# A change to a kernel

A Trainium2 kernel in raw Bass. Each change is traced through the code before it is run; then its result is given, and at the end why.

## The inputs

From the reference program:

~~~python
D_MODEL = 1024
BATCH = 1
SEQ = 512
DEPTH = 1
DEC_BATCH = 8
DEC_SEQ = 1
PAST_LEN = 4096
PAGE_SIZE = 128
N_HEADS_A = 4
DK_A = 128
DV_A = 256
MLSTM_CHUNK = 128
D_B = 1024
N_GROUPS_B = 4
DG_B = D_B // N_GROUPS_B
CHUNK_B = 128
D_FF = 2816
CONV_W = 3
EPS = 1e-6
P_IN = 2 * N_HEADS_A * DK_A + 2 * N_HEADS_A * DV_A + 2 * N_HEADS_A + 2 * D_B + 2 * D_MODEL
kernel_name = "hybrid_mlstm_gmlp_convffn_step"
_drawn_inputs = setup_inputs
def setup_inputs(seed: int = 0) -> dict:
    key = jax.random.key(seed)
    ks = jax.random.split(key, 24)
    nrm = jax.random.normal
    f32 = jnp.float32
    inp = {}
    inp['x_prompt'] = nrm(ks[0], (BATCH, SEQ, D_MODEL), f32)
    inp['x_sample'] = nrm(ks[1], (DEC_BATCH, DEC_SEQ, D_MODEL), f32)
    inp['state_mlstm_C'] = 0.5 * nrm(ks[2], (DEPTH, DEC_BATCH, N_HEADS_A, DV_A, DK_A), f32)
    inp['state_mlstm_n'] = 0.5 * nrm(ks[3], (DEPTH, DEC_BATCH, N_HEADS_A, DK_A), f32)
    inp['state_mlstm_m'] = nrm(ks[4], (DEPTH, DEC_BATCH, N_HEADS_A), f32)
    inp['state_ffn_conv'] = nrm(ks[5], (DEPTH, DEC_BATCH, CONV_W - 1, 2 * D_FF), f32)
    inp['w_in'] = nrm(ks[6], (DEPTH, D_MODEL, P_IN), f32) * D_MODEL ** -0.5
    inp['b_igate'] = -1.0 + 0.1 * nrm(ks[7], (DEPTH, N_HEADS_A), f32)
    inp['b_fgate'] = 3.0 + 0.1 * nrm(ks[8], (DEPTH, N_HEADS_A), f32)
    inp['g_norm1'] = 1.0 + 0.05 * nrm(ks[9], (DEPTH, D_MODEL), f32)
    inp['g_vnorm'] = 1.0 + 0.05 * nrm(ks[10], (DEPTH, D_B), f32)
    inp['w_spatial'] = 0.5 * nrm(ks[11], (DEPTH, N_GROUPS_B, CHUNK_B, CHUNK_B), f32) * CHUNK_B ** -0.5
    inp['b_spatial'] = 1.0 + 0.1 * nrm(ks[12], (DEPTH, N_GROUPS_B, CHUNK_B), f32)
    inp['w_branch_a'] = nrm(ks[13], (DEPTH, N_HEADS_A * DV_A, D_MODEL), f32) * (N_HEADS_A * DV_A) ** -0.5
    inp['w_branch_b'] = nrm(ks[14], (DEPTH, D_B, D_MODEL), f32) * D_B ** -0.5
    inp['w_out'] = nrm(ks[15], (DEPTH, D_MODEL, D_MODEL), f32) * D_MODEL ** -0.5
    inp['g_norm2'] = 1.0 + 0.05 * nrm(ks[16], (DEPTH, D_MODEL), f32)
    inp['w_up'] = nrm(ks[17], (DEPTH, D_MODEL, 2 * D_FF), f32) * D_MODEL ** -0.5
    inp['conv_w'] = nrm(ks[18], (DEPTH, CONV_W, 2 * D_FF), f32) * CONV_W ** -0.5
    inp['conv_b'] = 0.02 * nrm(ks[19], (DEPTH, 2 * D_FF), f32)
    inp['w_down'] = nrm(ks[20], (DEPTH, D_FF, D_MODEL), f32) * D_FF ** -0.5
    inp['g_final'] = 1.0 + 0.05 * nrm(ks[21], (D_MODEL,), f32)
    return inp
def setup_inputs(seed=0):
    import zlib
    import numpy as np
    out = dict(_drawn_inputs(seed))
    spreads = {}
    factors = {'conv_b': 4.364}
    for name, (base, spread) in spreads.items():
        noise = np.random.default_rng([zlib.crc32(name.encode()), seed]).standard_normal(out[name].shape)
        drawn = base * np.exp(spread * noise) if base else spread * noise
        out[name] = __import__('jax').numpy.asarray(drawn.astype(out[name].dtype))
    for name, factor in factors.items():
        out[name] = (out[name] * factor).astype(out[name].dtype)
    return out
~~~

## The kernel

This version passes the check below. Parts that the changes do not touch are left out, as marked.

~~~python
from contextlib import ExitStack
import concourse.bass as bass
from concourse import mybir
F32 = mybir.dt.float32
F32R = mybir.dt.float32r
ALU = mybir.AluOpType
ACT = mybir.ActivationFunctionType
AX_X = mybir.AxisListType.X
P = 128
D_MODEL, SEQ, NB = 1024, 512, 8
NH, DK, DV = 4, 128, 256
NG, D_FF, CONV_W = 4, 2816, 3
EPS = 1e-6
TOK = SEQ + NB
HALF = TOK // 2
KT = D_MODEL // P
NC = SEQ // P
FT = D_FF // P
# ... lines 19 to 26 left out
S_V = S_K + NH
S_O = S_V + 8
S_BY = S_O + 8
S_AY = S_BY + 16
S_WO = S_AY + 16
S_UP = S_WO + 8
S_DN = S_UP + 2 * FT
DN_CUTS = (0, 8, 15, 22)
N_SLOTS = S_DN + 3 * KT
PARTS = (slice(0, 280), slice(280, TOK))
Y_DVE = (5, 6)
CH = 120
XN_AT = ((), (), (), (), (0, 1), (2, 3), (4, 5), (6, 7))
# ... lines 40 to 45 stand in the diff
class At:
    def __init__(self, c, i=None, s=0):
        self.c, self.i, self.s = c, i, s
    def __call__(self, extra=0):
        return self.c + extra if self.i is None else self.i * self.s + (self.c + extra)
    def half(self, extra=0):
        return self.c // 2 + extra if self.i is None else self.i * (self.s // 2) + (self.c // 2 + extra)
    def plus(self, k):
        return At(self.c + k, self.i, self.s)
def hybrid_layer(nc, ins, outs):
    with ExitStack() as ctx:
# ... lines 57 to 59 left out
        assert fence is not None
        def at(name, shape, offset, dt=F32):
            return nc.alloc_sbuf_tensor_at(name, shape, dt, offset=base + offset)
        def sb(name, shape, dt=F32):
            return ctx.enter_context(nc.sbuf_tensor(name, shape, dt))
        def sem(name):
            return ctx.enter_context(nc.semaphore(name))
        XB = KT * TOK * 4
        xh = at("xh", [P, KT, TOK], 0, F32R)
        xl = at("xl", [P, KT, TOK], XB, F32R)
# ... lines 70 to 80 left out
        mh = at("mh", [P, KT, TOK], 2 * XB, F32R)
        ml = at("ml", [P, KT, TOK], 3 * XB, F32R)
# ... lines 83 to 92 left out
        hah = at("hah", [P, KT, TOK], 4 * XB, F32R)
        hal = at("hal", [P, KT, TOK], 5 * XB, F32R)
# ... lines 95 to 109 left out
        M0 = 6 * XB
        x0 = at("x0", [P, KT, TOK], M0)
        c_ring = at("c_ring", [P, 4, KT, DK], M0)
        merged = at("merged", [P, KT, TOK], M0)
        x1 = at("x1", [P, KT, TOK], M0)
        Q0 = 7 * XB
        qT = at("qT", [P, NH, TOK], Q0)
        k_tok = at("k_tok", [P, NC, NH, DK], Q0 + 8320)
        v_tok = at("v_tok", [P, NC, NH, DVA], Q0 + 16512)
        sd = at("sd", [P, NH, NC, P], Q0 + 32960)
        G0 = Q0 + 16512
# ... lines 121 to 125 left out
        g3 = at("g3", [P, SEQ], G0 + 10336)
        lfe = at("lfe", [NH, TOK], G0 + 12384)
        nmm = at("nmm", [NH, SEQ], G0 + 14464)
        ghi = at("ghi", [32 + NH, TOK], G0 + 14464)
# ... lines 130 to 135 stand in the diff
        raw = [raw_pair[:, t, :] for t in range(2)]
        whi = [at(f"whi{t}", [P, KT * P], R0 + 8192 + 4096 * t, F32R) for t in range(2)]
        wlo = [at(f"wlo{t}", [P, KT * P], R0 + 16384 + 4096 * t, F32R) for t in range(2)]
        assert R0 + 24576 == ARENA
# ... lines 140 to 144 left out
        assert sp_place is not None
# ... lines 146 to 151 left out
        assert ftmp_place is not None
        ftmp = [nc.alloc_sbuf_tensor_at(f"ftmp{t}", [P, TOK], F32, offset=ftmp_at + 2080 * t) for t in range(2)]
        rbcf = ftmp[0]
        rows = [at("row0", [P, ROWB], 4 * XB), at("row1", [P, ROWB], 4 * XB + 4160), row2,
# ... lines 156 to 158 left out
        assert stage is not None
        def st(name, shape, offset):
            return nc.alloc_sbuf_tensor_at(name, shape, F32, offset=stage_at + offset)
        acct = st("acct", [P, NC, P], 0)
        sqt = st("sqt", [P, NC, P], 2048)
        vst = [st(f"vst{t}", [P, NC, P], 2048 * t) for t in range(2)]
        wq = st("wq", [P, SEQ], 0)
        kv = st("kv", [P, KT, DK], 0)
        hn = [st(f"hn{t}", [P, DV], 1024 * t) for t in range(2)]
        sc = st("sc", [P, NB, 4 * NH], 4096)
        wv = st("wv", [P, NB, KT], 4608)
        wvq = st("wvq", [P, NB, KT], 4864)
        def spare(name, offset):
            return nc.alloc_sbuf_tensor_at(name, [P, P], F32, offset=sp_at + offset)
# ... lines 173 to 178 stand in the diff
        w00 = sb("w00", [P, NG])
        gb = sb("gb", [NH, 2])
        eps = sb("eps", [P, 1])
        unused = sb("unused", [P, 1])
# ... lines 183 to 199 left out
        nd = sb("nd", [P, 2, 3])
        out_ps = [ctx.enter_context(nc.psum_tensor(f"out{t}", [P, 2, 512], F32)) for t in range(2)]
        trp = [ctx.enter_context(nc.psum_tensor(f"trp{t}", [P, NC, P], F32)) for t in range(2)]
        aux = ctx.enter_context(nc.psum_tensor("aux", [P, 2, 512], F32))
# ... lines 204 to 209 stand in the diff
            return slice(W_CUTS[q] * P, W_CUTS[q + 1] * P)
        scratch = nc.dram_tensor("scratch", (NB, ROW), F32).ap()
        maxima = nc.dram_tensor("maxima", (NH, SEQ), F32).ap()
        s_x = [sem(f"x_loaded{k}") for k in range(KT)]
# ... lines 214 to 235 left out
        s_xh = sem("x_hi")
        s_xn = sem("x_lo")
        w_loaded = [sem(f"w_loaded{t}") for t in range(2)]
        w_hi = sem("w_hi")
        w_lo = sem("w_lo")
        done = sem("slots_done")
        evac = [sem(f"bank_emptied{t}") for t in range(2)]
# ... lines 243 to 279 left out
        s_unit = sem("unit_products_done")
        s_st = sem("state_ready")
        s_rd = sem("unit_denominator")
        s_ht = sem("unit_transposed")
        s_p = sem("ha_product")
        s_hah = sem("ha_hi")
        s_hal = sem("ha_lo")
        s_ms = sem("merged_sum")
# ... lines 288 to 293 stand in the diff
        s_acc = sem("norm2_sums")
        s_ss2 = sem("norm2_broadcast")
        s_std2 = sem("norm2_std")
        s_ffl = sem("ffn_consts_loaded")
        s_scv = sem("sample_conv_ready")
# ... lines 299 to 325 left out
        def evacuated(eng, n):
            eng.wait_ge(evac[n.c % 2], n.half(2))
        block = ctx.enter_context(nc.Block())
        @block.sync
        def _(sp):
            def load(n, src, width=KT * P):
                p = n.c % 2
                if n.c >= 2:
                    sp.wait_ge(w_lo, n(-1))
                sp.dma_start(raw[p][:, 0:width], src).then_inc(w_loaded[p], 16)
            def load_slots(first, last):
                with sp.Fori(0, (last - first) // 2) as i:
                    for t in range(2):
                        n = At(first + t, i, 2)
                        load(n, wp[n()])
                if (last - first) % 2:
                    load(At(last - 1), wp[last - 1])
            wp = ins["w_slots"]
            def first_load(q):
                sp.dma_start(raw_pair[:, :, piece(q)], wp[1:3, :, piece(q)].rearrange("t p c -> p t c")).then_inc(s_fw[q], 16)
            def load_x(k):
                sp.dma_start(x0[:, k, :], ins["x_all"][:, k, :]).then_inc(s_x[k], 16)
            sp.dma_start(gains[:, :, :], ins["gains"]).then_inc(s_g, 16)
# ... lines 349 to 352 left out
            for t in range(2):
                sp.dma_start(raw[t][:, piece(2)], wp[1 + t][:, piece(2)]).then_inc(w_loaded[t], 16)
            for k in range(5, KT):
                load_x(k)
            sp.dma_start(gb[:, :], ins["gate_b"]).then_inc(s_const, 16)
            load(At(S_GATE), wp[0])
            load_slots(3, S_K)
            sp.wait_ge(s_xn, KT)
            for b in range(4):
                sp.dma_start(c_ring[:, b, :, :], ins["C_state"][b]).then_inc(s_cl[b], 16)
                load(At(S_K + b), wp[S_K + b])
            load_slots(S_V, S_O)
            sp.wait_ge(s_scr, 16)
            sp.dma_start(sc[:, :, :], scratch[:, ROWB:ROW].unsqueeze(0).broadcast_to([P, NB, 4 * NH])).then_inc(s_scal, 16)
            def load_row(b):
                sp.dma_start(rows[b % 4][:, :], scratch[b:b + 1, 0:ROWB].broadcast_to([P, ROWB])).then_inc(s_bc[b % 4], 16)
            for b in range(3):
                load_row(b)
                load(At(S_O + b), wp[S_O + b])
            sp.wait_ge(tr_done, B_UNIT)
            load_row(3)
            load(At(S_O + 3), wp[S_O + 3])
            for b in range(NB):
                t = b % 4
                sp.wait_ge(s_cn, b + 2)
                sp.dma_start(outs["C_sample"][b], c_ring[:, t, :, :]).then_inc(s_cs[t], 16)
                load(At(S_O + 4 + b), wp[S_O + 4 + b])
                if b + 4 < NB:
# ... lines 381 to 387 stand in the diff
                    load(At(S_DN + s, i, 6), ins["w_dn"][i * 2 + s // 3, :, a * P:b * P], (b - a) * P)
            def store_y(a, j0, j1):
                sp.dma_start(outs["y"][:, j0:j1, PARTS[a]], y[:, j0:j1, PARTS[a]]).then_inc(s_yout, 16)
            sp.wait_ge(s_y, Y_DVE[0])
            store_y(0, 0, Y_DVE[0])
            sp.wait_ge(s_yp, KT - Y_DVE[0])
            store_y(0, Y_DVE[0], KT)
            for j0, j1 in ((0, 1), (1, 3), (3, 5), (5, Y_DVE[1])):
                sp.wait_ge(s_y, Y_DVE[0] + j1)
                store_y(1, j0, j1)
            sp.wait_ge(s_yout, 16 * 8)
        @block.scalar
        def _(act):
            def A(out, in_, func=ACT.Copy, **kw_):
                return act.activation(out, in_, func, **kw_)
            def split(n, width=KT * P):
                p = n.c % 2
                act.wait_ge(w_loaded[p], n.half(1) * 16)
                if n.c >= 2:
                    act.wait_ge(done, n())
                A(whi[p][:, 0:width], raw[p][:, 0:width]).then_inc(w_hi, 1)
            def ready(n):
                act.wait_ge(done, n(2))
            def apart():
                act.wait_ge(done, 1)
            def both(t):
                return t.rearrange("p (a b) -> p a b", a=2)
            def out2(n):
                return out_ps[n.c % 2][:, :, 0:HALF]
# ... lines 417 to 420 left out
            for k in range(3):
                act.dma_start(x0[:, k, :], ins["x_all"][:, k, :]).then_inc(s_x[k], 16)
            act.wait_ge(s_init, 1)
            table_of_sqrt()
            def first_hi(t, q):
                if q < 2:
                    act.wait_ge(s_fw[q], 16)
                else:
                    act.wait_ge(w_loaded[t], 16)
                A(whi[t][:, piece(q)], raw[t][:, piece(q)]).then_inc(s_fh if q < 2 else w_hi, 1)
# ... lines 431 to 437 left out
            for k in range(KT):
                if k == 4:
                    act.wait_ge(w_loaded[0], 32)
                    act.wait_ge(done, At(S_GATE)())
                    A(gate_cols(whi[0]), gate_cols(raw[0])).then_inc(w_hi, 1)
                    A(both(ftmp[0][:, :]), out2(At(S_FIRST))).then_inc(evac[0], 1)
# ... lines 444 to 446 left out
            A(both(ftmp[1][:, :]), out2(At(S_FIRST + 1))).then_inc(evac[1], 1)
            act.wait_ge(s_ss1, 1)
            act.wait_ge(s_init, 1)
            A(both(rbc1[:, :]), aux[:, :, 0:HALF], ACT.Sqrt, bias=eps[:, :], scale=1.0 / D_MODEL).then_inc(s_std, 1)
            ready(At(S_GATE))
            A(both(glo[:, :]), out_ps[0][GW:GW + 32 + NH, :, 0:HALF])
            A(both(ghi[:, :]), out_ps[0][0:32 + NH, :, 0:HALF]).then_inc(evac[0], 1)
            def normed_hi(k):
                act.wait_ge(s_xr, k + 1)
                A(xh[:, k, :], x0[:, k, :], scale=gains[:, 0, k:k + 1]).then_inc(s_xh, 1)
            def vb_gelu(j):
# ... lines 458 to 463 left out
                A(ftmp[j % 2][:, :], ftmp[j % 2][:, :], ACT.Gelu_apprx_tanh).then_inc(s_vbg, 1)
# ... lines 465 to 481 left out
            def q_step(j):
# ... lines 483 to 485 left out
                A(both(qT[:, j, :]), out2(n)).then_inc(evac[n.c % 2], 1)
# ... lines 487 to 493 left out
            def u_step(i, t, first=False):
# ... lines 495 to 504 left out
                A(both(ftmp[t][:, :]), out2(n), ACT.Gelu_apprx_tanh).then_inc(evac[n.c % 2], 1)
                apart()
                act.wait_ge(s_hbp, i * 2 + (t + 1))
                A(hbh[:, j, 0:SEQ], ftmp[t][:, 0:SEQ]).then_inc(s_hbh, 1)
# ... lines 509 to 529 left out
            for h in range(NH):
# ... lines 531 to 540 left out
                A(both(ftmp[h % 2][:, :]), out2(n), scale=DK ** -0.5).then_inc(evac[n.c % 2], 1)
# ... lines 542 to 546 left out
            def v_step(i, t, first=False):
# ... lines 548 to 557 left out
                A(both(ftmp[t][:, :]), out2(n)).then_inc(evac[n.c % 2], 1)
# ... lines 559 to 569 left out
            def o_step(i, t):
# ... lines 571 to 581 left out
                A(both(so[:, b, :]), out2(n), ACT.Sigmoid).then_inc(evac[n.c % 2], 1)
            with act.Fori(0, 2) as i:
# ... lines 584 to 586 left out
            A(hah[:, :, SEQ:TOK], so[:, :, SEQ:TOK]).then_inc(s_hah, 1)
            with act.Fori(0, NC) as c:
                for t in range(4):
# ... lines 590 to 593 left out
                    split(n.plus(2))
                    if t % 2 == 0:
                        ready(n)
                        if t == 0:
                            act.wait_ge(s_hal, 1)
                        A(both(ftmp[t // 2][:, :]), out2(n), ACT.Sigmoid).then_inc(evac[n.c % 2], 1)
                    apart()
# ... lines 601 to 614 stand in the diff
                    split(n.plus(2))
                    apart()
                    act.wait_ge(s_x1, i * 2 + (t + 1))
                    A(x2h[:, i * 2 + t, :], x1[:, i * 2 + t, :], scale=gains[:, 2, bass.ds(i * 2 + t, 1)]).then_inc(s_x2h, 1)
            def up_step(i, first=False, last=False):
                for t in range(2):
                    width = (DN_CUTS[t + 1] - DN_CUTS[t]) * P if last else KT * P
                    n = At(S_UP + t, i, 2)
                    if first and t == 0:
                        act.wait_ge(s_ss2, 1)
                        A(both(rbc2[:, :]), aux[:, :, 0:HALF], ACT.Sqrt, bias=eps[:, :], scale=1.0 / D_MODEL)\
                            .then_inc(s_std2, 1)
                    split(n.plus(2), width)
                    apart()
# ... lines 629 to 642 left out
            def split_last():
                n = At(N_SLOTS - 1)
                act.wait_ge(w_loaded[n.c % 2], n.half(1) * 16)
                act.wait_ge(s_nc, 2 * FT)
                A(whi_last[:, :], raw[n.c % 2][:, 0:LAST]).then_inc(s_wh, 1)
# ... lines 648 to 687 left out
            A(nd[0:CH, 0, 0:2], out_ps[S_DN % 2][0:CH, :, 0], ACT.Sqrt, bias=eps[0:CH, :], scale=1.0 / D_MODEL).then_inc(s_stdf, 1)
# ... lines 689 to 695 left out
        def _(dve):
            TT, TS, STT = dve.tensor_tensor, dve.tensor_scalar, dve.scalar_tensor_tensor
            def low(n, width=KT * P):
                p = n.c % 2
                dve.wait_ge(w_hi, n(1))
                TT(wlo[p][:, 0:width], raw[p][:, 0:width], whi[p][:, 0:width].bitcast(F32), ALU.subtract)\
                    .then_inc(w_lo, 1)
            def ready(n):
                dve.wait_ge(done, n(2))
            def both(t):
                return t.rearrange("p (a b) -> p a b", a=2)
            def out2(n):
                return out_ps[n.c % 2][:, :, 0:HALF]
            dve.memset(eps[:, :], EPS).then_inc(done, 1)
            dve.memset(mrun[:, :], 0.0).then_inc(s_init, 1)
            dve.memset(ones[:, :], 1.0).then_inc(evac[0], 1)
            dve.memset(nd[:, :, :], 0.0).then_inc(evac[1], 1)
# ... lines 713 to 715 left out
            def first_low(t, q):
                if q < 2:
                    dve.wait_ge(s_fh, 2 * q + t + 1)
                else:
                    dve.wait_ge(w_hi, t + 1)
                TT(wlo[t][:, piece(q)], raw[t][:, piece(q)], whi[t][:, piece(q)].bitcast(F32), ALU.subtract)\
                    .then_inc(s_fl if q < 2 else w_lo, 1)
            dve.wait_ge(s_g, 16)
            for k in range(KT):
                dve.wait_ge(s_xuh, k + 1)
                STT(xul[:, k, :], x0[:, k, :], gains[:, 0, k:k + 1], xuh[:, k, :].bitcast(F32),
                    ALU.mult, ALU.subtract).then_inc(s_xu, 1)
# ... lines 728 to 732 left out
            for k in range(2, KT):
                if k == 4:
                    dve.wait_ge(w_hi, At(S_GATE)(1))
                    TT(gate_cols(whi[0], 1), gate_cols(raw[0]), gate_cols(whi[0]).bitcast(F32), ALU.subtract)\
                        .then_inc(w_lo, 1)
# ... lines 738 to 745 left out
            def normed_low(k):
                dve.wait_ge(s_xh, k + 1)
                STT(xl[:, k, :], x0[:, k, :], gains[:, 0, k:k + 1], xh[:, k, :].bitcast(F32),
                    ALU.mult, ALU.subtract).then_inc(s_xn, 1)
            def scaled_vb(j):
# ... lines 751 to 754 left out
                TT(both(ftmp[j % 2][:, :]), out2(n), both(rbc1[:, :]), ALU.mult).then_inc(evac[n.c % 2], 1)
# ... lines 756 to 786 left out
            def gate_outputs():
# ... lines 788 to 791 left out
                last = mmax[:, :].rearrange("h (c t) -> h c t", c=NC)[:, :, P - 1]
# ... lines 793 to 840 left out
            def v_stage(i, t):
                cols = bass.ds(i * 2 * P + t * P, P) if not isinstance(i, int) else slice((i * 2 + t) * P, (i * 2 + t + 1) * P)
# ... lines 843 to 845 left out
            def u_step(i, t, last=False):
# ... lines 847 to 860 left out
                TT(hbl[:, j, 0:SEQ], ftmp[t][:, 0:SEQ], hbh[:, j, 0:SEQ].bitcast(F32), ALU.subtract).then_inc(s_hbl, 1)
# ... lines 862 to 882 left out
            TT(hbl[:, :, SEQ:TOK], us[:, :, :], hbh[:, :, SEQ:TOK].bitcast(F32), ALU.subtract).then_inc(s_hbl, 1)
# ... lines 884 to 977 left out
            TT(hal[:, :, SEQ:TOK], so[:, :, SEQ:TOK], hah[:, :, SEQ:TOK].bitcast(F32), ALU.subtract).then_inc(s_hal, 1)
            with dve.Fori(0, NC) as c:
                for t in range(4):
# ... lines 981 to 988 left out
                    dve.wait_ge(s_unit, c * 4 + (t + 1))
                    STT(state[:, t, :], state[:, t, :], decay[:, c, t:t + 1], aux[:, 0, 0:DVA], ALU.mult, ALU.add)\
                        .then_inc(s_st, 1)
                    low(n.plus(2))
                    dve.wait_ge(s_ht, c * 4 + (t + 1))
                    part = (slice(None), slice(2 * t, 2 * t + 2), bass.ds(c * P, P))
                    TT(so[part], so[part], aux[:, 1, 0:DV].rearrange("p (a b) -> p a b", a=2), ALU.mult).then_inc(s_p, 1)
                    if t % 2 == 1:
                        ready(n)
                        evacuated(dve, n.plus(-1))
                        for r in range(4):
                            dve.wait_ge(s_cs[r], 32)
                        TT(both(merged[:, c * 2 + t // 2, :]), both(ftmp[t // 2][:, :]), out2(n), ALU.mult)\
# ... lines 1002 to 1018 stand in the diff
                    n = At(S_WO + t, i, 2)
                    j = i * 2 + t
                    ready(n)
                    TT(both(x1[:, j, :]), out2(n), both(xres[:, j, :]), ALU.add).then_inc(evac[n.c % 2], 1)
                    dve.drain()
                    dve.nop().then_inc(s_x1, 1)
                    low(n.plus(2))
                    dve.wait_ge(s_x2h, i * 2 + (t + 1))
                    STT(x2l[:, j, :], x1[:, j, :], gains[:, 2, bass.ds(j, 1)], x2h[:, j, :].bitcast(F32),
                        ALU.mult, ALU.subtract).then_inc(s_x2, 1)
            def hidden_low(i):
                dve.wait_ge(s_ah, i + 1)
                TT(actl[:, i, :], silu[:, :], acth[:, i, :].bitcast(F32), ALU.subtract).then_inc(s_al, 1)
            def up_step(i, first=False, last=False):
                for t in range(2):
# ... lines 1034 to 1045 left out
                    TT(both(up[t][:, 2:2 + TOK]), out2(n), both(rbc2[:, :]), ALU.mult).then_inc(evac[n.c % 2], 1)
# ... lines 1047 to 1071 left out
            def dn_tile(i, t, last=False):
# ... lines 1073 to 1078 left out
                dve.wait_ge(done, At(S_DN + 3 * t + 2, i, 6)(2))
                bank = (S_DN + t) % 2
                o = out_ps[bank][:, :, 0:HALF]
                TT(both(x1[:, j, :]), o, both(x1[:, j, :]), ALU.add).then_inc(evac[bank], 1)
# ... lines 1083 to 1085 left out
                TT(acc[:, :], acc[:, :], sqa[:, :], ALU.add).then_inc(s_accf, 1)
# ... lines 1087 to 1109 left out
            TT(sqa[:, PARTS[0]], sqa[:, PARTS[0]], acc[:, PARTS[0]], ALU.add).then_inc(s_sqs, 1)
# ... lines 1111 to 1118 left out
        def _(pool):
# ... lines 1120 to 1129 left out
            pool.wait_ge(done, At(S_VB + 2)(2))
# ... lines 1131 to 1133 left out
            pool.dma_start(ws[:, :, :], ins["w_sT"]).then_inc(s_ws, 16)
            pool.dma_start(gvrow[:, :], ins["g_vrow"].broadcast_to([P, D_MODEL])).then_inc(s_cp, 16)
            pool.dma_start(bs[:, :, :].rearrange("p g t -> p (g t)"), ins["b_s"].broadcast_to([P, NG * P])).then_inc(s_cp, 16)
            pool.dma_start(w00[:, :], ins["w_s00"].broadcast_to([P, NG])).then_inc(s_cp, 16)
# ... lines 1138 to 1140 left out
            def squares(jt, t):
                pool.wait_ge(tre[t], jt.half(2))
# ... lines 1143 to 1158 left out
            pool.tensor_tensor(acct[:, :, :], acct[:, :, :], sqt[:, :, :], ALU.add).then_inc(s_vss, 1)
# ... lines 1160 to 1164 left out
            pool.dma_start(n_s[:, :], ins["n_state"]).then_inc(s_ss, 16)
            pool.dma_start(srt[:, 2, :], ins["m_state"]).then_inc(s_ss, 16)
# ... lines 1167 to 1187 left out
            def stage_unit(c, t, first=False):
                if not (first and t < 2):
                    pool.wait_ge(s_unit, c * 4 + (t - 1))
                span = bass.ds(c * P, P) if not isinstance(c, int) else slice(c * P, (c + 1) * P)
                pool.tensor_copy(sds[t % 2][:, :], sd[:, t, c, :])
                pool.tensor_copy(qs[t % 2][:, :], qT[:, t, span])
                pool.tensor_tensor(kw[t % 2][:, :], k_tok[:, c, t, :], wlast[:, c, t:t + 1].broadcast_to([P, P]), ALU.mult)\
                    .then_inc(s_stg, 1)
            for t in range(4):
                stage_unit(0, t, True)
# ... lines 1198 to 1207 stand in the diff
            pool.wait_ge(s_ffl, 32)
            pool.dma_start(outs["conv_old"], cst[:, :, 1, :]).then_inc(s_out, 16)
            wb = lambda k: cwb[:, :, k:k + 1].broadcast_to([P, 2 * FT, NB])
            pool.tensor_tensor(sconv[:, :, :], cst[:, :, 0, :], wb(0), ALU.mult)
            pool.tensor_tensor(sct[:, :, :], cst[:, :, 1, :], wb(1), ALU.mult)
            pool.drain()
            pool.tensor_tensor(sconv[:, :, :], sconv[:, :, :], wb(3), ALU.add)
            pool.drain()
            pool.tensor_tensor(sconv[:, :, :], sconv[:, :, :], sct[:, :, :], ALU.add).then_inc(s_scv, 1)
            pool.memset(acc[:, :], 0.0)
            pool.drain()
            for j in range(KT):
# ... lines 1220 to 1222 left out
                pool.tensor_tensor(acc[:, :], acc[:, :], sqa[:, :], ALU.add)
                pool.drain()
            pool.nop().then_inc(s_acc, 1)
            with pool.Fori(0, FT) as i:
# ... lines 1227 to 1240 left out
        def _(pe):
            def MM(*a, **k):
                return pe.matmul(*a, **k)
            def tile(n, hi, lo, k0=0, nk=KT, bank=None, use=None, start=True, stop=True, mid=None, mid_at=3, each=None, end=None):
                p = n.c % 2
                pe.wait_ge(w_lo, n(1))
                if start:
                    pe.wait_ge(evac[p if bank is None else bank], n.half(1) if use is None else use)
                o = out_ps[p if bank is None else bank]
                for k in range(nk):
                    if each is not None:
                        pe.wait_ge(each, k + 1)
                    w = slice(k * P, (k + 1) * P)
                    for wt, x in ((whi[p], hi), (whi[p], lo), (wlo[p], hi)):
                        for a in range(2):
                            m = MM(o[:, a, 0:HALF], wt[:, w], x[:, k0 + k, a * HALF:(a + 1) * HALF],
                                   start=start and k == 0 and wt is whi[p] and x is hi,
                                   stop=stop and k == nk - 1 and wt is wlo[p])
                    if k == mid_at and mid is not None:
                        mid()
                m.then_inc(done, 1)
                if end is not None:
                    end()
            def transposes(b, evn, vb=None):
# ... lines 1265 to 1268 left out
                pe.wait_ge(tre[b.c % 2], b.half(1))
# ... lines 1270 to 1279 left out
            pe.wait_ge(evac[0], 1)
            for _ in range(WARM):
                MM(aux[:, 0, 0:P], ones[:, :], ones[:, :], start=True, stop=True)
            def first_pair():
                def part(t, k, wt, x):
# ... lines 1285 to 1293 left out
                for t in range(2):
                    pe.wait_ge(evac[t], 1)
# ... lines 1296 to 1306 left out
                for t in range(2):
# ... lines 1308 to 1312 left out
                    m.then_inc(done, 1)
            def gate_tile():
                pe.wait_ge(w_lo, At(S_GATE)(1))
                pe.wait_ge(evac[0], At(S_GATE).half(1))
# ... lines 1317 to 1323 left out
                m.then_inc(done, 1)
# ... lines 1325 to 1331 left out
            def v_sums():
                pe.wait_ge(s_ssm, 1)
                MM(aux[:, 1, 80:88], ones[:, :], cq[:, :], start=True, stop=True).then_inc(s_ssk, 1)
# ... lines 1335 to 1338 left out
            def spatial(i, t):
                b = At(B_SP + t, i, 2)
                pe.wait_ge(s_vst, i * 2 + (t + 1))
                pe.wait_ge(tre[t], b.half(1))
# ... lines 1343 to 1345 left out
            def gate_columns():
# ... lines 1347 to 1351 left out
                MM(aux[0:NB, 1, 68:72], lf[:, SEQ:TOK], ident[0:NH, 0:NH], start=True, stop=True).then_inc(s_gcd, 1)
# ... lines 1353 to 1388 left out
            def unit_products(c, t, first=False):
                b = At(B_UNIT + t, c, 4)
                pe.wait_ge(s_stg, c * 4 + (t + 1))
                pe.wait_ge(tre[t % 2], b.half(1))
                pe.wait_ge(s_st, c * 4 + (t + 1))
                num = trp[t % 2][:, :, :].rearrange("p a b -> p (a b)")[:, 0:DVA]
                if not first:
                    MM(num, qs[t % 2][:, :], state[:, t, :], start=True, stop=False)
                MM(num, sds[t % 2][:, :], v_tok[:, c, t, :], start=first, stop=True).then_inc(s_num, 1)
                MM(aux[:, 0, 0:DVA], kw[t % 2][:, :], v_tok[:, c, t, :], start=True, stop=True).then_inc(s_unit, 1)
            def unit_transposes(c, t):
                b = At(B_UNIT + t, c, 4)
                pe.wait_ge(tre[t % 2], b.half(2))
# ... lines 1402 to 1405 left out
            def by_tile(c, t, first=False):
                xs = (xh, xl) if t % 2 == 0 else (hbh, hbl)
                tile(At(S_BY + t, c, 4), *xs, mid_at=1, mid=lambda: unit_products(c, t, first),
                     end=lambda: unit_transposes(c, t))
            for t in range(4):
                by_tile(0, t, True)
# ... lines 1412 to 1421 stand in the diff
                for t in range(2):
                    tile(At(S_WO + t, i, 2), mh, ml)
            def norm_sums(ready, count, signal):
                pe.wait_ge(ready, count)
                for a in range(2):
                    m = MM(aux[:, a, 0:HALF], ones[:, :], acc[:, a * HALF:(a + 1) * HALF], start=True, stop=True)
# ... lines 1428 to 1430 left out
            with pe.Fori(1, FT) as i:
                for t in range(2):
                    tile(At(S_UP + t, i, 2), x2h, x2l)
            def dn_pair(i, first=False, count=6):
                for s in range(count):
                    t, q = s // 3, s % 3
                    bank = (S_DN + t) % 2
                    n = At(S_DN + s, i, 6)
# ... lines 1439 to 1442 left out
            def first_sums():
                pe.wait_ge(s_sqs, 1)
                MM(aux[:, 0, PARTS[0]], ones[:, :], sqa[:, PARTS[0]], start=True, stop=True).then_inc(s_ssf, 1)
            def last_tile():
                c = N_SLOTS - 3
                bank = (S_DN + 1) % 2
                pe.wait_ge(evac[bank], At(S_DN + 1, 3, 2).half(1))
                for a, h in enumerate(PARTS):
                    for q in range(3):
                        if a == 0 and q < 2:
                            pe.wait_ge(w_lo, c + q + 1)
# ... lines 1454 to 1491 left out
def kernel(**inputs):
# ... lines 1493 to 1500 left out
    q0, k0, v0, o0 = 0, hk, 2 * hk, 2 * hk + hv
# ... lines 1502 to 1516 left out
    x_all = np.concatenate([a["x_prompt"][0], a["x_sample"][:, 0]], axis=0).T.reshape(KT, P, TOK)
    cols = lambda v: v.reshape(KT, P).T
# ... lines 1519 to 1532 left out
    feed, ins, outs = {}, {}, {}
    for name, v in arrays.items():
        v = np.ascontiguousarray(v)
        feed[f"in_{name}"] = v
        ins[name] = nc.dram_tensor(f"in_{name}", v.shape, mybir.dt.from_np(v.dtype), kind="ExternalInput").ap()
    for name, shape in _OUTS.items():
        outs[name] = nc.dram_tensor(f"out_{name}", shape, F32, kind="ExternalOutput").ap()
# ... lines 1540 to 1555 left out
~~~

## The check

Each version is built for the chip and then run in the instruction-level simulator with its race detector on. The run must end, and the outputs must be finite and agree with the reference within bounds. A version can fail by a data race, a semaphore race, a deadlock, NaN or inf, wrong values, a read of memory that it has not written, or a refusal by the build. The simulator fills memory that was never written with NaN and refuses most reads of bytes that still belong to an earlier tile.

## Change 1, to the kernel above

~~~diff
--- before.py
+++ after.py
@@ -40,6 +40,8 @@
 WARM = 10
 GW = 64
 W_CUTS = (0, 2, 4, 8)
+PLAIN = 4
+HW = KT * P // 2
 B_VB, B_SP, B_K, B_V, B_UNIT = 0, 8, 16, 20, 28
 ROWB = 2 * NH * DK
 ROW = ROWB + 4 * NH
@@ -130,6 +132,11 @@
         glo = at("glo", [32 + NH, TOK], G0 + 12384)
         assert Q0 + 41152 <= 165952
         xres = at("xres", [P, KT, TOK], Q0)
+        th = at("th", [P, 4, KT // 2, HALF], Q0, F32R)
+        tl = at("tl", [P, 4, KT // 2, HALF], Q0 + XB, F32R)
+        tf = at("tf", [P, 4, KT // 2, HALF], Q0 + XB)
+        wsum = at("wsum", [P, 4, HW], Q0 + 41152)
+        assert Q0 + 41152 + 16 * HW <= 165952
         acth = at("acth", [P, FT, TOK], Q0, F32R)
         R0 = 165952
         raw_pair = at("raw_pair", [P, 2, KT * P], R0)
@@ -173,6 +180,7 @@
         sds = [spare(f"sds{t}", 512 * t) for t in range(2)]
         qs = [spare(f"qs{t}", 1024 + 512 * t) for t in range(2)]
         kw = [spare(f"kw{t}", 2048 + 512 * t) for t in range(2)]
+        gtmp = st("gtmp", [P, 4, HALF], 0)
         acc = st("acc", [P, TOK], 0)
         sqa = st("sqa", [P, TOK], 2080)
         gains = sb("gains", [P, 4, KT])
@@ -204,6 +212,20 @@
         scale_copy = trp[0][:, :, :].rearrange("p a b -> p (a b)")[:, 0:2 * CH]
         def gate_cols(t, part=0):
             return t[:, :].rearrange("p (k m) -> p k m", k=KT)[:, :, part * GW:(part + 1) * GW]
+        class Pair:
+            def __init__(self, q):
+                self.q = q
+                self.n = [At(S_AY + 2 * PLAIN + 4 * q + t) for t in range(4)]
+                self.t0, self.t1 = self.n[0].c % 2, self.n[1].c % 2
+                self.j = PLAIN + 2 * q
+                self.a, self.d = (out_ps[self.t0][:, r, 0:HALF] for r in range(2))
+                self.b, self.c = (out_ps[self.t1][:, r, 0:HALF] for r in range(2))
+                r0, r1 = raw[self.t0], raw[self.t1]
+                self.a11, self.a12, self.a21, self.a22 = r0[:, 0:HW], r0[:, HW:], r1[:, 0:HW], r1[:, HW:]
+                self.factor = (self.a11, self.a22, self.a12, wsum[:, 1, :], wsum[:, 0, :], wsum[:, 2, :], wsum[:, 3, :])
+            def place(self, w, f):
+                return w[self.t0 if f % 4 < 2 else self.t1][:, (f % 2) * HW:(f % 2 + 1) * HW]
+        pairs_w = [Pair(q) for q in range((KT - PLAIN) // 2)]
         def vb_slot(j):
             return At(S_FIRST + j if j < 2 else S_VB + j)
         def piece(q):
@@ -288,6 +310,19 @@
         s_mh = sem("merged_hi")
         s_m = sem("merged_lo")
         s_xres = sem("residual_loaded")
+        s_bt = sem("x_combinations")
+        s_th = sem("x_combinations_hi")
+        s_tl = sem("x_combinations_lo")
+        s_sw = sem("weight_sums")
+        s_ch = sem("factor_hi")
+        s_pl = sem("factor_lo")
+        s_pd = sem("products_done")
+        s_pc = sem("product_copied")
+        s_u2 = sem("first_product_sum")
+        s_c2 = sem("second_gate_sums")
+        s_gs = sem("gate_sigmoids")
+        s_nh = sem("branch_half_hi")
+        s_nl = sem("branch_half_lo")
         s_x1 = sem("x1_ready")
         s_x2h = sem("x2_hi")
         s_x2 = sem("x2_lo")
@@ -381,7 +416,15 @@
                     load_row(b + 4)
                     sp.wait_ge(s_cs[t], 16)
                     sp.dma_start(c_ring[:, t, :, :], ins["C_state"][b + 4]).then_inc(s_cl[t], 16)
-            load_slots(S_O + 4 + NB, S_DN)
+            load_slots(S_O + 4 + NB, S_AY + 2 * PLAIN)
+            for pr in pairs_w:
+                n0, n1, n2, n3 = pr.n
+                load(n0, wp[n0.c])
+                load(n1, wp[n0.c + 2])
+                sp.wait_ge(s_pl, 7 * pr.q + 3)
+                sp.dma_start(raw[pr.t0][:, :], wp[n0.c + 1]).then_inc(w_loaded[pr.t0], 16)
+                sp.dma_start(raw[pr.t1][:, :], wp[n0.c + 3]).then_inc(w_loaded[pr.t1], 16)
+            load_slots(S_WO, S_DN)
             with sp.Fori(0, KT // 2) as i:
                 for s in range(6):
                     a, b = DN_CUTS[s % 3], DN_CUTS[s % 3 + 1]
@@ -601,14 +644,82 @@
                     act.wait_ge(s_p, c * 4 + (t + 2))
                     A(hah[:, 2 * t:2 * t + 2, bass.ds(c * P, P)], so[:, 2 * t:2 * t + 2, bass.ds(c * P, P)])\
                         .then_inc(s_hah, 1)
-            with act.Fori(0, KT) as i:
-                n = At(S_AY, i, 2)
-                split(n.plus(2))
+            def merged_hi(j):
+                act.wait_ge(s_ms, j + 1)
+                A(mh[:, j, :], merged[:, j, :]).then_inc(s_mh, 1)
+            def x_combination_hi(r):
+                act.wait_ge(s_bt, r + 1)
+                A(th[:, r, :, :], tf[:, r, :, :]).then_inc(s_th, 1)
+            def factor_hi(pr, f):
+                A(pr.place(whi, f), pr.factor[f]).then_inc(s_ch, 1)
+            def first_factors_hi(pr):
+                act.wait_ge(w_loaded[pr.t0], pr.n[0].half(1) * 16)
+                act.wait_ge(done, pr.n[0]())
+                factor_hi(pr, 0)
+                act.wait_ge(w_loaded[pr.t1], pr.n[1].half(1) * 16)
+                factor_hi(pr, 1)
+            def next_factors_hi(pr):
+                act.wait_ge(done, pr.n[1]())
+                factor_hi(pr, 2)
+                act.wait_ge(s_sw, 4 * pr.q + 4)
+                factor_hi(pr, 3)
+            def ay_plain(i):
+                n = At(S_AY + 2 * i)
+                last = i == PLAIN - 1
+                if last:
+                    first_factors_hi(pairs_w[0])
+                else:
+                    split(n.plus(2))
+                ready(n)
                 A(both(ftmp[0][:, :]), out2(n), ACT.Sigmoid).then_inc(evac[n.c % 2], 1)
-                split(n.plus(3))
-                apart()
-                act.wait_ge(s_ms, i + 1)
-                A(mh[:, i, :], merged[:, i, :]).then_inc(s_mh, 1)
+                if i == 1:
+                    x_combination_hi(0)
+                    x_combination_hi(1)
+                if last:
+                    next_factors_hi(pairs_w[0])
+                else:
+                    split(n.plus(3))
+                merged_hi(i)
+                if i == 1:
+                    x_combination_hi(2)
+                    x_combination_hi(3)
+            def ay_pair(pr):
+                q, (n0, n1, n2, n3) = pr.q, pr.n
+                act.wait_ge(s_pd, 6 * q + 1)
+                A(gtmp[:, 0, :], pr.a).then_inc(s_pc, 1)
+                factor_hi(pr, 4)
+                act.wait_ge(s_pd, 6 * q + 2)
+                factor_hi(pr, 5)
+                act.wait_ge(s_pd, 6 * q + 3)
+                factor_hi(pr, 6)
+                act.wait_ge(s_c2, 2 * q + 1)
+                A(ftmp[0][:, 0:HALF], ftmp[0][:, 0:HALF], ACT.Sigmoid).then_inc(s_gs, 1)
+                act.wait_ge(s_pd, 6 * q + 5)
+                A(gtmp[:, 1, :], pr.c).then_inc(s_pc, 1)
+                act.wait_ge(w_loaded[pr.t0], n2.half(1) * 16)
+                A(whi[pr.t0][:, 0:HW], raw[pr.t0][:, 0:HW]).then_inc(s_nh, 1)
+                act.wait_ge(s_pd, 6 * q + 6)
+                A(whi[pr.t0][:, HW:], raw[pr.t0][:, HW:]).then_inc(w_hi, 3)
+                act.wait_ge(s_c2, 2 * q + 2)
+                A(ftmp[1][:, :], ftmp[1][:, :], ACT.Sigmoid).then_inc(s_gs, 1)
+                split(n3)
+                evacuated(act, n1)
+                A(ftmp[0][:, HALF:TOK], ftmp[0][:, HALF:TOK], ACT.Sigmoid).then_inc(s_gs, 1)
+                last = pr is pairs_w[-1]
+                if last:
+                    split(At(S_WO))
+                else:
+                    first_factors_hi(pairs_w[q + 1])
+                merged_hi(pr.j)
+                if last:
+                    split(At(S_WO + 1))
+                else:
+                    next_factors_hi(pairs_w[q + 1])
+                merged_hi(pr.j + 1)
+            for i in range(PLAIN):
+                ay_plain(i)
+            for pr in pairs_w:
+                ay_pair(pr)
             with act.Fori(0, KT // 2) as i:
                 for t in range(2):
                     n = At(S_WO + t, i, 2)
@@ -1002,17 +1113,119 @@
                             .then_inc(evac[n.c % 2], 1)
                     dve.wait_ge(s_hah, c * 4 + (t + 2))
                     TT(hal[part], so[part], hah[part].bitcast(F32), ALU.subtract).then_inc(s_hal, 1)
-            with dve.Fori(0, KT) as i:
-                n = At(S_AY + 1, i, 2)
-                low(n.plus(1))
+            def x_sum(r, k0, h):
+                cols = slice(h * HALF, (h + 1) * HALF)
+                part = (slice(None), slice(k0, k0 + KT // 2), cols)
+                TT(tf[:, r, :, :], xh[part].bitcast(F32), xl[part].bitcast(F32), ALU.add)
+            def x_difference(r, r0, r1):
+                TT(tf[:, r, :, :], tf[:, r0, :, :], tf[:, r1, :, :], ALU.subtract).then_inc(s_bt, 1)
+            def x_combination_low(r):
+                dve.wait_ge(s_th, r + 1)
+                TT(tl[:, r, :, :], tf[:, r, :, :], th[:, r, :, :].bitcast(F32), ALU.subtract).then_inc(s_tl, 1)
+            def branch_gated(n, j, g):
                 ready(n)
+                TT(both(ftmp[g][:, :]), both(ftmp[g][:, :]), out2(n), ALU.mult).then_inc(evac[n.c % 2], 1)
+                dve.drain()
+                TT(merged[:, j, :], merged[:, j, :], ftmp[g][:, :], ALU.add).then_inc(s_ms, 1)
+            def merged_low(j):
+                dve.wait_ge(s_mh, j + 1)
+                TT(ml[:, j, :], merged[:, j, :], mh[:, j, :].bitcast(F32), ALU.subtract).then_inc(s_m, 1)
+            def factor_low(pr, f):
+                dve.wait_ge(s_ch, 7 * pr.q + f + 1)
+                TT(pr.place(wlo, f), pr.factor[f], pr.place(whi, f).bitcast(F32), ALU.subtract).then_inc(s_pl, 1)
+            def weight_sums(pr):
+                for n in pr.n[0:2]:
+                    dve.wait_ge(w_loaded[n.c % 2], n.half(1) * 16)
+                TT(wsum[:, 0, :], pr.a21, pr.a22, ALU.add).then_inc(s_sw, 1)
+                dve.drain()
+                TT(wsum[:, 1, :], wsum[:, 0, :], pr.a11, ALU.subtract).then_inc(s_sw, 1)
+                TT(wsum[:, 2, :], pr.a11, pr.a21, ALU.subtract).then_inc(s_sw, 1)
+                dve.drain()
+                TT(wsum[:, 3, :], pr.a12, wsum[:, 1, :], ALU.subtract).then_inc(s_sw, 1)
+            def ay_plain(i):
+                n = At(S_AY + 1 + 2 * i)
+                last = i == PLAIN - 1
+                if last:
+                    weight_sums(pairs_w[0])
+                    factor_low(pairs_w[0], 0)
+                    factor_low(pairs_w[0], 1)
+                else:
+                    low(n.plus(1))
+                if i == 0:
+                    x_sum(0, 0, 0)
+                    x_sum(1, 0, 1)
+                    x_sum(2, KT // 2, 1)
+                if i == 1:
+                    dve.drain()
+                    x_difference(2, 2, 0)
+                    dve.drain()
+                    x_difference(3, 3, 2)
+                if i == 2:
+                    x_combination_low(2)
+                    x_combination_low(3)
                 evacuated(dve, n.plus(-1))
-                TT(both(ftmp[0][:, :]), both(ftmp[0][:, :]), out2(n), ALU.mult).then_inc(evac[n.c % 2], 1)
+                branch_gated(n, i, 0)
+                if last:
+                    factor_low(pairs_w[0], 2)
+                    factor_low(pairs_w[0], 3)
+                else:
+                    low(n.plus(2))
+                merged_low(i)
+                if i == 0:
+                    x_sum(3, KT // 2, 0)
+                    dve.drain()
+                    x_difference(0, 1, 0)
+                    x_difference(1, 2, 1)
+                if i == 1:
+                    x_combination_low(0)
+                    x_combination_low(1)
+            def ay_pair(pr):
+                q, (n0, n1, n2, n3) = pr.q, pr.n
+                factor_low(pr, 4)
+                factor_low(pr, 5)
+                dve.wait_ge(s_pc, 2 * q + 1)
+                dve.wait_ge(s_pd, 6 * q + 3)
+                TT(ftmp[0][:, 0:HALF], gtmp[:, 0, :], pr.a, ALU.add).then_inc(s_c2, 1)
+                factor_low(pr, 6)
+                dve.wait_ge(s_pd, 6 * q + 4)
+                TT(gtmp[:, 2, :], gtmp[:, 0, :], pr.b, ALU.add).then_inc(s_u2, 1)
+                dve.wait_ge(s_pc, 2 * q + 2)
                 dve.drain()
-                TT(merged[:, i, :], merged[:, i, :], ftmp[0][:, :], ALU.add).then_inc(s_ms, 1)
-                low(n.plus(2))
-                dve.wait_ge(s_mh, i + 1)
-                TT(ml[:, i, :], merged[:, i, :], mh[:, i, :].bitcast(F32), ALU.subtract).then_inc(s_m, 1)
+                TT(gtmp[:, 3, :], gtmp[:, 2, :], gtmp[:, 1, :], ALU.add)
+                dve.wait_ge(s_nh, q + 1)
+                TT(wlo[pr.t0][:, 0:HW], raw[pr.t0][:, 0:HW], whi[pr.t0][:, 0:HW].bitcast(F32), ALU.subtract).then_inc(s_nl, 1)
+                dve.wait_ge(s_pd, 6 * q + 6)
+                TT(gtmp[:, 2, :], gtmp[:, 2, :], pr.b, ALU.add)
+                dve.drain()
+                TT(ftmp[1][:, 0:HALF], gtmp[:, 2, :], pr.d, ALU.add).then_inc(evac[pr.t0], 1)
+                TT(ftmp[1][:, HALF:TOK], gtmp[:, 2, :], gtmp[:, 1, :], ALU.add).then_inc(s_c2, 1)
+                dve.wait_ge(w_hi, n2(1))
+                TT(wlo[pr.t0][:, HW:], raw[pr.t0][:, HW:], whi[pr.t0][:, HW:].bitcast(F32), ALU.subtract).then_inc(w_lo, 3)
+                ready(n1)
+                TT(ftmp[0][:, HALF:TOK], gtmp[:, 3, :], pr.c, ALU.add).then_inc(evac[pr.t1], 1)
+                low(n3)
+                last = pr is pairs_w[-1]
+                dve.wait_ge(s_gs, 3 * q + 3)
+                branch_gated(n2, pr.j, 0)
+                if last:
+                    low(At(S_WO))
+                    merged_low(pr.j)
+                else:
+                    weight_sums(pairs_w[q + 1])
+                    factor_low(pairs_w[q + 1], 0)
+                    merged_low(pr.j)
+                    factor_low(pairs_w[q + 1], 1)
+                branch_gated(n3, pr.j + 1, 1)
+                if last:
+                    low(At(S_WO + 1))
+                else:
+                    factor_low(pairs_w[q + 1], 2)
+                    factor_low(pairs_w[q + 1], 3)
+                merged_low(pr.j + 1)
+            for i in range(PLAIN):
+                ay_plain(i)
+            for pr in pairs_w:
+                ay_pair(pr)
             dve.wait_ge(s_xres, 16)
             with dve.Fori(0, KT // 2) as i:
                 for t in range(2):
@@ -1198,10 +1411,10 @@
             with pool.Fori(1, NC) as c:
                 for t in range(4):
                     stage_unit(c, t)
-            pool.wait_ge(s_unit, NC * NH)
-            pool.dma_start(xres[:, :, :], ins["x_all"]).then_inc(s_xres, 16)
             pool.wait_ge(s_st, NC * NH + 1)
             pool.dma_start(outs["state"], state[:, :, :]).then_inc(s_out, 16)
+            pool.wait_ge(done, pairs_w[-1].n[1](2))
+            pool.dma_start(xres[:, :, :], ins["x_all"]).then_inc(s_xres, 16)
             pool.wait_ge(done, S_WO + 1)
             pool.dma_start(cst[:, :, :, :], ins["conv_state"]).then_inc(s_ffl, 16)
             pool.dma_start(cwb[:, :, :], ins["conv_wb"]).then_inc(s_ffl, 16)
@@ -1412,10 +1625,56 @@
             with pe.Fori(1, NC) as c:
                 for t in range(4):
                     by_tile(c, t)
-            with pe.Fori(0, KT) as i:
+            with pe.Fori(0, PLAIN) as i:
                 tile(At(S_AY, i, 2), xh, xl)
                 pe.wait_ge(s_hal, NC * NH + 1)
                 tile(At(S_AY + 1, i, 2), hah, hal)
+            def product(pr, f, o, x_hi, x_lo):
+                pe.wait_ge(s_pl, 7 * pr.q + f + 1)
+                wh, wl = pr.place(whi, f), pr.place(wlo, f)
+                for k in range(KT // 2):
+                    w = slice(k * P, (k + 1) * P)
+                    MM(o, wh[:, w], x_hi[:, k, :], start=k == 0, stop=False)
+                    MM(o, wh[:, w], x_lo[:, k, :], start=False, stop=False)
+                    m = MM(o, wl[:, w], x_hi[:, k, :], start=False, stop=k == KT // 2 - 1)
+                return m
+            def x_quarter(k, h):
+                part = (slice(None), slice(k * KT // 2, (k + 1) * KT // 2), slice(h * HALF, (h + 1) * HALF))
+                return xh[part], xl[part]
+            def x_combination(r):
+                return th[:, r, :, :], tl[:, r, :, :]
+            def gate_pair(pr):
+                q, (n0, n1, n2, n3) = pr.q, pr.n
+                pe.wait_ge(evac[pr.t0], n0.half(1))
+                product(pr, 0, pr.a, *x_quarter(0, 0)).then_inc(s_pd, 1)
+                pe.wait_ge(s_tl, 4)
+                product(pr, 1, pr.d, *x_combination(3)).then_inc(s_pd, 1)
+                pe.wait_ge(s_pc, 2 * q + 1)
+                product(pr, 2, pr.a, *x_quarter(1, 0)).then_inc(s_pd, 1)
+                pe.wait_ge(evac[pr.t1], n1.half(1))
+                product(pr, 3, pr.b, *x_combination(2)).then_inc(s_pd, 1)
+                product(pr, 4, pr.c, *x_combination(0)).then_inc(s_pd, 1)
+                pe.wait_ge(s_u2, q + 1)
+                product(pr, 5, pr.b, *x_combination(1)).then_inc(s_pd, 1)
+                pe.wait_ge(s_pc, 2 * q + 2)
+                product(pr, 6, pr.c, *x_quarter(1, 1)).then_inc(done, 2)
+            def branch_tile(pr):
+                n = pr.n[2]
+                pe.wait_ge(s_nl, pr.q + 1)
+                pe.wait_ge(evac[pr.t0], n.half(1))
+                for k in range(KT):
+                    if k == KT // 2:
+                        pe.wait_ge(w_lo, n(1))
+                    w = slice(k * P, (k + 1) * P)
+                    for wt, x in ((whi[pr.t0], hah), (whi[pr.t0], hal), (wlo[pr.t0], hah)):
+                        for a in range(2):
+                            m = MM(out_ps[pr.t0][:, a, 0:HALF], wt[:, w], x[:, k, a * HALF:(a + 1) * HALF],
+                                   start=k == 0 and wt is whi[pr.t0] and x is hah, stop=k == KT - 1 and wt is wlo[pr.t0])
+                m.then_inc(done, 1)
+            for pr in pairs_w:
+                gate_pair(pr)
+                branch_tile(pr)
+                tile(pr.n[3], hah, hal)
             tile(At(S_WO), mh, ml, each=s_m)
             tile(At(S_WO + 1), mh, ml)
             with pe.Fori(1, 4) as i:
~~~

### Trace

1. Hunks in order.
 - Constants: `PLAIN = 4`, `HW = 512`.
 - Arena: `th`, `tl`, `tf` over Q0, and `wsum` at Q0+41152.
 - Stage: `gtmp`, 4160 bytes at offset 0.
 - Class `Pair`: slots n0..n3, PSUM views a, d (bank pair t0) and b, c (t1), the seven factors.
 - Thirteen semaphores: `s_bt`, `s_th`, `s_tl`, `s_sw`, `s_ch`, `s_pl`, `s_pd`, `s_pc`, `s_u2`, `s_c2`, `s_gs`, `s_nh`, `s_nl`.
 - Sync: plain slots loaded as before, then pairs in the order gate, gate, branch, branch.
 - Scalar and vector: the AY loop becomes `ay_plain` for 4 columns plus `ay_pair` for 2 pairs.
 - Pool: the `xres` load moves behind the last pair.
 - PE: `product`, `gate_pair`, `branch_tile`.

2. Space. XB = 8*520*4 = 16640 and Q0 = 116480. `th` is 4*4*260*4 = 16640 bytes, so `tl` and `tf` cover Q0+16640 to Q0+33280. `wsum` is 4*512*4 = 8192 bytes from 157632 to 165824, which passes its assertion against 165952. `gtmp` takes the same 4160 bytes as `acc` and `sqa` together. Whether a left-out placement uses the gap under `wsum` is not visible, so nothing is claimed about it.

3. Does `tf` overwrite live data? `x_sum(0..2)` writes Q0+16640 to Q0+29120, over `v_tok`. The vector queue has passed `dve.wait_ge(s_unit, c * 4 + (t + 1))` up to 16, and that increment is on the last product that reads `v_tok`. `x_sum(3)` reaches 320 bytes into `sd`, whose last pool copy precedes `s_stg` 16, which PE awaits before `s_unit` 16. Closed by those waits.

4. X combinations. tf0 = B11, tf1 = B12, tf2 = B22, tf3 = B21. After a drain, tf0 = B12-B11 and tf1 = B22-B12; then tf2 = B22-T1 and, after another drain, tf3 = B21-T2. `s_bt` counts 1 to 4 for r = 0 to 3. ACT takes r = 0, 1 in the middle of i = 1 and r = 2, 3 at its end. The in-place lows wait on `s_th` r+1, giving `s_tl` = 4 in trip 2. This closes.

5. Algebra of a pair. Factors in order are A11, A22, A12, S2, S1, S3, S4 with S1 = A21+A22, S2 = S1-A11, S3 = A11-A21, S4 = A12-S2. The products are P1, -P4, P2, P6, P5, P7, P3. The sums give C11 = P1+P2, U2 = P1+P6, C12 = U2+P5+P3, C21 = U2+P7-P4 and C22 = U2+P7+P5. The values would be right if the code ran through.

6. PSUM reuse. a is rewritten after `s_pc` 2q+1, b after `s_u2`, c after `s_pc` 2q+2. The four views lie in different banks, and each read waits for the product's `s_pd` or `done`. The `evac[t0]` increment sits on the last read of d, and a was read earlier on the same queue. No same-bank overlap is left unordered here.

7. Slot counts. Before a pair, `done` is n0+1, and product 6 adds 2, giving n0+3 = `n1(2)`. `w_hi` and `w_lo` gain 3 each at n2, reaching n2+1, which `dve.wait_ge(w_hi, n2(1))` expects. The Trainium skill gives compute increments as 1; whether the builder limits `then_inc(w_hi, 3)` is not shown.

8. Entry to pair 0 on ACT, in `ay_plain(3)`: `first_factors_hi` runs factors 0 and 1 (`s_ch` = 2) once n0 and n1 are loaded. Those loads wait on `w_lo` n0-1 and n1-1, both supplied by plain slots. Then the gate sigmoid, then `next_factors_hi`: factor 2 (`s_ch` = 3), then `act.wait_ge(s_sw, 4 * pr.q + 4)`, which is `s_sw` >= 4 for q = 0.

9. Who supplies four? Only `weight_sums` increments `s_sw`:
 - `TT(wsum[:, 0, :], pr.a21, pr.a22, ALU.add).then_inc(s_sw, 1)` gives 1.
 - `TT(wsum[:, 1, :], wsum[:, 0, :], pr.a11, ALU.subtract).then_inc(s_sw, 1)` gives 2.
 - `TT(wsum[:, 2, :], pr.a11, pr.a21, ALU.subtract).then_inc(s_sw, 1)` gives 3.
 - `TT(wsum[:, 3, :], pr.a12, wsum[:, 1, :], ALU.subtract)` has no increment.
 So one call leaves `s_sw` at 3 while the wait's stride is 4 per pair.

10. Could the second call unblock it? `weight_sums(pairs_w[1])` is issued in `ay_pair(pairs_w[0])` on the vector queue. Before it, that queue runs `factor_low(pairs_w[0], 3)` at the end of `ay_plain(3)`, which waits `s_ch` >= 4. The fourth `s_ch` comes from `factor_hi(pr, 3)`, directly behind ACT's wait for `s_sw` 4. ACT waits for DVE, and DVE waits for ACT. Left-out lines belong to the old kernel, where `s_sw` does not exist, so no other source is possible.

11. What follows. `merged_hi(3)` sits behind the stuck wait. PE runs products 0 to 2 (product 2 waits `s_pc` 1, an increment in `ay_pair`), so it in fact stops before product 2, and `s_pd` ends at 2. Sync gets `s_pl` 3 from factors 0 to 2, loads the branch slots, then stops in the next pair. Pool stops at `pool.wait_ge(done, pairs_w[-1].n[1](2))`. No queue reaches its end.

12. Remaining places. Raw reuse is guarded by `s_pl` 7q+3, after the sums and the three direct factors on the vector queue. The `xres` load waits for pair 1's last product, so `th` and `tl` are dead by then. Neither holds a fault that precedes the stall.

13. Weighing. The missing fourth `s_sw` increment is certain on every schedule and stops pair 0 before any output from it. The increments of 2 and 3 are only a small build doubt. The forecast is a deadlock between the scalar and vector queues.

Verdict before the run: it deadlocks (chance of passing: 3 in 100).

### Result

The version passed the check. It also gave the right result on a Trainium2 chip.

## Why change 1 passed

A near version failed with a data race:

~~~text
PsumBankConflict: PSUM bank conflict (core 0): DVE READ(out0) and the earlier Activation READ(out0) both use PSUM bank 1, partitions 0-31, and nothing orders them: the earlier instruction is Activation instruction #351 and engine DVE is only synchronized with Activation instructions through #349.
Prior Instruction I-1355 : ACT Activation wait:S[products_done]>=5 out=[dt.float32@gtmp_145_set+260:[[1040, 128], [1, 260]]] in=[dt.float32@out0_set+512:[[1024, 128], [1, 260]], 0, 1, 0] func=ActivationFunctionType.Copy  update:S[product_copied]++1
[cut]
~~~

From that version to this one:

~~~diff
--- before.py
+++ after.py
@@ -319,5 +319,5 @@
         s_pd = sem("products_done")
         s_pc = sem("product_copied")
-        s_u2 = sem("product_sums")
+        s_u2 = sem("first_product_sum")
         s_c2 = sem("second_gate_sums")
         s_gs = sem("gate_sigmoids")
@@ -1190,7 +1190,7 @@
                 dve.wait_ge(s_pd, 6 * q + 4)
                 TT(gtmp[:, 2, :], gtmp[:, 0, :], pr.b, ALU.add).then_inc(s_u2, 1)
-                dve.wait_ge(s_pd, 6 * q + 5)
+                dve.wait_ge(s_pc, 2 * q + 2)
                 dve.drain()
-                TT(gtmp[:, 3, :], gtmp[:, 2, :], pr.c, ALU.add).then_inc(s_u2, 1)
+                TT(gtmp[:, 3, :], gtmp[:, 2, :], gtmp[:, 1, :], ALU.add)
                 dve.wait_ge(s_nh, q + 1)
                 TT(wlo[pr.t0][:, 0:HW], raw[pr.t0][:, 0:HW], whi[pr.t0][:, 0:HW].bitcast(F32), ALU.subtract).then_inc(s_nl, 1)
@@ -1199,5 +1199,4 @@
                 dve.drain()
                 TT(ftmp[1][:, 0:HALF], gtmp[:, 2, :], pr.d, ALU.add).then_inc(evac[pr.t0], 1)
-                dve.wait_ge(s_pc, 2 * q + 2)
                 TT(ftmp[1][:, HALF:TOK], gtmp[:, 2, :], gtmp[:, 1, :], ALU.add).then_inc(s_c2, 1)
                 dve.wait_ge(w_hi, n2(1))
@@ -1656,8 +1655,7 @@
                 product(pr, 3, pr.b, *x_combination(2)).then_inc(s_pd, 1)
                 product(pr, 4, pr.c, *x_combination(0)).then_inc(s_pd, 1)
-                pe.wait_ge(s_u2, 2 * q + 1)
+                pe.wait_ge(s_u2, q + 1)
                 product(pr, 5, pr.b, *x_combination(1)).then_inc(s_pd, 1)
                 pe.wait_ge(s_pc, 2 * q + 2)
-                pe.wait_ge(s_u2, 2 * q + 2)
                 product(pr, 6, pr.c, *x_quarter(1, 1)).then_inc(done, 2)
             def branch_tile(pr):
~~~

The easiest place to break is bank `pr.c`, which the scalar and vector queues both want after product 4. The scalar engine copies it: `act.wait_ge(s_pd, 6 * q + 5)`, then `A(gtmp[:, 1, :], pr.c).then_inc(s_pc, 1)`. The vector engine now waits `dve.wait_ge(s_pc, 2 * q + 2)` and adds the SBUF copy, `gtmp[:, 1, :]`, not the bank.

In the near version the vector queue also waited only on `s_pd` 6q+5 and then read `pr.c`. The message shows the Activation read of `out0` at +512 into `gtmp` at +260, which is that copy. The DVE read is cut from the message, but this add is the only vector read of `pr.c` that the near version issues before a wait on that copy.

The deciding rule is the Trainium skill's PSUM page: ScalarE and VectorE may not access one bank and quadrant at once, two reads included. The message applies it.

With the bank read gone, product 6 needs only `s_pc` 2q+2 before overwriting c, so one `s_u2` per pair is enough. The later vector read of `pr.c` follows `ready(n1)`, hence product 6, hence the copy. For `pr.a`, `dve.wait_ge(s_pc, 2 * q + 1)` does the same job. The near version on a chip: not run.

The trace in hindsight. Step 9 went wrong: it quoted `TT(wsum[:, 3, :], pr.a12, wsum[:, 1, :], ALU.subtract)` as having no increment. The printed line ends in `.then_inc(s_sw, 1)`, so `weight_sums` gives four per pair and meets `act.wait_ge(s_sw, 4 * pr.q + 4)`. Rereading that one line removes the deadlock. Steps 10, 11 and 13 fall with it, including the claim that `s_pd` ends at 2.

Step 6 reached the right banks but gave `s_pc` 2q+2 only as the guard for rewriting c. It declared no overlap without pairing the scalar copy of c with the vector add that follows, which is the place where the near version failed. The claimed second concern, increments of 3 in step 7, is absent: the build accepted them.

To carry over. When two engines each use a matmul result, pair their reads of the PSUM bank and find the semaphore between them, since a shared wait on the product does not order the two reads. Before claiming a missing increment, reread the whole printed line and compare its count with the wait's stride.
